# A change to a kernel

A Trainium2 kernel in Tile for eight cores. Each change is traced through the code before it is run; then its result is given, and at the end why.

## The inputs

From the reference program:

~~~python
D_MODEL = 1024
BATCH = 1
SEQ = 512
DEPTH = 2
MIX_WIDTH = D_MODEL
ATTN_HEADS = 8
ATTN_HEAD_DIM = 64
ATTN_DIM = ATTN_HEADS * ATTN_HEAD_DIM
CONV_DIM = D_MODEL // 4
CONV_WIDTH = 3
POOL_WINDOWS = (2, 4, 8, 16)
N_POOL_GROUPS = len(POOL_WINDOWS)
POOL_DIM = D_MODEL // 4
POOL_GD = POOL_DIM // N_POOL_GROUPS
D_FF = 2816
Q_BLOCK = 128
RMS_EPS = 1e-6
SPLIT_SIZES = (ATTN_DIM, ATTN_DIM, ATTN_DIM, CONV_DIM, CONV_DIM, CONV_DIM, POOL_DIM)
IN_PROJ_WIDTH = sum(SPLIT_SIZES)
SPLIT_POINTS = tuple(int(v) for v in np.cumsum(SPLIT_SIZES)[:-1])
kernel_name = "hybrid_sbattn_shortconv_pool_macaron"
_drawn_inputs = setup_float32
def setup_float32(seed: int = 0) -> dict:
    key = jax.random.key(0)
    ks = jax.random.split(key, 11)
    f32 = jnp.float32
    x = jax.random.normal(ks[0], (BATCH, SEQ, D_MODEL), f32)
    norm_g = 1.0 + 0.05 * jax.random.normal(ks[1], (DEPTH, 6, D_MODEL), f32)
    ffn_w_gate = jax.random.normal(ks[2], (DEPTH, 2, D_MODEL, D_FF), f32) * D_MODEL ** -0.5
    ffn_w_up = jax.random.normal(ks[3], (DEPTH, 2, D_MODEL, D_FF), f32) * D_MODEL ** -0.5
    ffn_w_down = jax.random.normal(ks[4], (DEPTH, 2, D_FF, D_MODEL), f32) * D_FF ** -0.5
    w_in = jax.random.normal(ks[5], (DEPTH, D_MODEL, IN_PROJ_WIDTH), f32) * D_MODEL ** -0.5
    conv_w = jax.random.normal(ks[6], (DEPTH, CONV_WIDTH, CONV_DIM), f32) * CONV_WIDTH ** -0.5
    pool_w = jax.random.normal(ks[7], (DEPTH, N_POOL_GROUPS, POOL_GD, POOL_GD), f32) * POOL_GD ** -0.5
    pool_scale = 1.0 + 0.05 * jax.random.normal(ks[8], (DEPTH, POOL_DIM), f32)
    w_out = jax.random.normal(ks[9], (DEPTH, MIX_WIDTH, D_MODEL), f32) * MIX_WIDTH ** -0.5
    return {"x": x, "norm_g": norm_g, "ffn_w_gate": ffn_w_gate, "ffn_w_up": ffn_w_up,
            "ffn_w_down": ffn_w_down, "w_in": w_in, "conv_w": conv_w, "pool_w": pool_w,
            "pool_scale": pool_scale, "w_out": w_out}
def setup_float32(seed=0):
    import zlib
    import numpy as np
    out = dict(_drawn_inputs(seed))
    spreads = {}
    factors = {}
    for name, (base, spread) in spreads.items():
        noise = np.random.default_rng([zlib.crc32(name.encode()), seed]).standard_normal(out[name].shape)
        drawn = base * np.exp(spread * noise) if base else spread * noise
        out[name] = __import__('jax').numpy.asarray(drawn.astype(out[name].dtype))
    for name, factor in factors.items():
        out[name] = (out[name] * factor).astype(out[name].dtype)
    return out
def setup_inputs():
    return {k: jnp.asarray(v).astype(jnp.bfloat16) for k, v in setup_float32(0).items()}
~~~

## The kernel

This version passes the check below. Parts that the changes do not touch are left out, as marked.

~~~python
import numpy as np
import ml_dtypes
from concourse import mybir
import concourse.bass as bass
BF = mybir.dt.bfloat16
F32 = mybir.dt.float32
AF = mybir.ActivationFunctionType
ALU = mybir.AluOpType
GROUPS = [list(range(8))]
CORES = ("core_a", "core_b", "hbm")
D = 1024
SEQ = 512
EPS = 1e-6
RC = 128
NCH = SEQ // RC
F = RC // 8
FTS = (128, 128, 96)
NEG = -1.0e6
RS = 6.75
# ... lines 20 to 30 left out
def _tables():
# ... lines 32 to 34 left out
    ident = (s == q).astype(np.float32)
    ones = np.full((128, 128), RS / D, np.float32)
    mask = np.where(q < s, 0.0, NEG).astype(np.float32)
    common = np.concatenate([ident, ones, mask], 1).astype(bf)
    eps = np.zeros((128, 2, F), np.float64)
    for j, k2 in enumerate((4.0, 1.0)):
        eps[1:, j] = np.float64(bf(8 * k2 * EPS))
        eps[0, j] = D * k2 * EPS - eps[1:, j].sum(0)
    common = np.concatenate([common, eps.reshape(128, 2 * F).astype(bf)], 1)
    bands = []
    for w in (2, 4, 8, 16):
        inside = ((s <= q) & (s > q - w)).astype(np.float32)
        first = inside / np.minimum(q + 1, w) - ident
        diag = inside / w - ident
        prev = ((s - 128) > q - w).astype(np.float32) / w
        bands.append(np.stack([first, diag, prev], 1))
# ... lines 51 to 98 stand in the diff
        self.eng, self.cost, self.deps, self.fn = eng, cost, deps, fn
        self.alloc, self.free, self.ready = alloc, free, ready
        self.users, self.left, self.prio, self.done, self.inst, self.gate = [], 0, 0.0, None, None, None
class Plan:
    SAME = {"PE": 0, "ACT": 130, "DVE": 127, "POOL": 130}
    LAG = {"PE": 197, "ACT": 200, "DVE": 180, "AG": 0, "RS": 0, "LD": 0, "POOL": 200, "OUT": 0, "LD0": 0}
    def __init__(self, rings):
        self.ops, self.rings, self.rank = [], rings, 0
    def add(self, eng, cost, deps, fn, alloc=None, free=None, ready=0):
        deps = [d for d in deps if d is not None]
        op = Op(eng, cost, deps, fn, alloc, free, ready)
        for d in deps:
            d.users.append(op)
        op.marks = getattr(fn, '__name__', '') in ('sig', 'vcopy', 'ev', 'sq0', 'keep', 'atcopy')
        op.left, op.rank = len(deps), self.rank
        self.ops.append(op)
        return op
    def order(self):
        for op in reversed(self.ops):
            lat = {"AG": 1900, "RS": 3200}.get(op.eng, op.cost + 150)
            op.prio = lat + max([u.prio for u in op.users], default=0.0)
# ... lines 120 to 126 stand in the diff
            if op.free is not None:
                frees.setdefault(op.free, []).append(op)
        avail = [op for op in self.ops if op.left == 0]
        out = []
        while avail:
            can, sends = [], 1e12
            for op in [max(avail, key=lambda o: o.score)] if ORDER else avail:
                unit = {"AG": "POOL", "RS": "POOL", "LD": "DMA", "LD0": "DMA"}.get(op.eng, op.eng)
                t = op.ready
                for d in op.deps:
                    t = max(t, d.done + (self.SAME if d.eng == op.eng else self.LAG)[d.eng])
                if op.alloc:
                    tag = op.alloc[0]
# ... lines 140 to 157 left out
            t0 = min(t for t, _ in can)
            t, op = max(((t, op) for t, op in can if t <= t0 + (40 if op.eng in ("PE", "DVE", "ACT") else 0)),
                        key=lambda z: z[1].score)
# ... lines 161 to 195 left out
def act(n):
    return 51 + 0.835 * n
def dve(n):
    return 69 + 1.04 * n
def mm(k, n=128):
    return k * n * 0.516
def kernel(tc, ins, outs):
    nc = tc.nc
    out = outs[0]
    pid = nc.partition_id()
# ... lines 206 to 209 left out
    def name(s):
        uid[0] += 1
        return f"{s}_{uid[0]}"
# ... lines 213 to 217 left out
    with tc.sbuf_pool(name="wts", bufs=1) as wp, tc.sbuf_pool(name="acts", bufs=2) as ap, \
# ... lines 219 to 223 left out
        ident, ones, maskneg = (common[:, j * 128:(j + 1) * 128] for j in range(3))
        epsv = common[:, 384:384 + 2 * F].rearrange("p (a f) -> p a f", f=F)
        graw = wp.tile([96, 128], BF, name="graw")
        xown = wp.tile([64, D], BF, name="xown")
# ... lines 228 to 230 left out
        def ffn_loads(l, i):
            wg = wp.tile([128, 8, 384], BF, name=f"wg{l}{i}")
            wu = wp.tile([128, 8, 384], BF, name=f"wu{l}{i}")
            wd = wp.tile([128, 3, D], BF, name=f"wd{l}{i}")
            nc.gpsimd.memset(wg[:, :, 352:384], 0.0)
            nc.gpsimd.memset(wu[:, :, 352:384], 0.0)
            W["f", l, i] = (wg, wu, wd)
            r = []
            for w, src in ((wg, ins["ffn_w_gate"]), (wu, ins["ffn_w_up"])):
                v = src[l, i].rearrange("(t p) f -> p t f", p=128)
                for h in range(2):
                    r.append([(w[:, 4 * h:4 * h + 4, 0:352], v[:, 4 * h:4 * h + 4, :])])
            r.append([(wd[:, 0, :], ins["ffn_w_down"][l, i, 0:128, :])])
            r.append([(wd[:, 1, :], ins["ffn_w_down"][l, i, 128:256, :]),
                      (wd[0:96, 2, :], ins["ffn_w_down"][l, i, 256:352, :])])
            return r
        def mix_loads(l):
            win = wp.tile([128, 8, 320], BF, name=f"win{l}")
            wo = wp.tile([128, D], BF, name=f"wo{l}")
            wpo = wp.tile([64, D], BF, name=f"wpo{l}")
            pw = wp.tile([32, 64], BF, name=f"pw{l}")
            psc = wp.tile([64, 1], BF, name=f"psc{l}")
            cwr = wp.tile([128, 3], BF, name=f"cwr{l}")
            W["m", l] = (win, wo, wpo, pw, psc, cwr)
            src = ins["w_in"][l].rearrange("(t p) c -> p t c", p=128)
            r, col = [], 0
            for off, n in ((0, 64), (512, 64), (2048, 32), (1536, 32), (1792, 32), (1024, 64), (2304, 32)):
                r.append([(win[:, :, col:col + n], src[:, :, bass.ds(pid * n + off, n)])])
                col += n
            r.append([(wo[0:64, :], ins["w_out"][l, bass.ds(pid * 64, 64), :]),
                      (wo[96:128, :], ins["w_out"][l, bass.ds(pid * 32 + 512, 32), :])])
            r.append([(wpo[:], ins["w_out"][l, bass.ds((pid // 2) * 64 + 768, 64), :]),
                      (pw[:], ins["pool_w"][l, 0]),
                      (psc[:], ins["pool_scale"][l].rearrange("(d o) -> d o", o=1)),
                      (cwr[64:96, :], ins["conv_w"][l, :, bass.ds(pid * 32, 32)].rearrange("k c -> c k"))])
            return r
        def load(piece, gate=None):
            for o, i_ in piece:
                after(nc.sync.dma_start(out=o, in_=i_), gate)
# ... lines 270 to 282 stand in the diff
            Pst[c] = ap.tile([128, RC * (c + 1) + 1], F32, tag=f"P{c}", bufs=1, name=f"P{c}")
            nc.gpsimd.memset(Pst[c][:, RC * (c + 1):RC * (c + 1) + 1], 1.0)
        ub = {}
        for c in range(NCH):
            ub[c] = wp.tile([128, RC + 2], BF, name=f"u{c}")
        nc.gpsimd.memset(ub[0][64:96, 0:2], 0.0)
        def bank(tag, dt=F32):
            return pp.tile([128, 512 if dt == F32 else 1024], dt, tag=tag, bufs=RINGS[tag], name=name(tag))
        RINGS = {"T": 6, "st": 1}
        plan = Plan(RINGS)
        add = plan.add
        I32 = mybir.dt.int32
        def rsq(y, mp, w, v, dep, free=None, cost=None):
            n = cost or dve(F)
            d = add("DVE", n, [dep], lambda: nc.vector.tensor_scalar(
                y().bitcast(I32), mp().bitcast(I32), -0.5, RMAGIC, ALU.mult, ALU.add))
            d = add("DVE", n, [d], lambda: nc.vector.tensor_tensor(w(), y(), y(), op=ALU.mult))
            d = add("DVE", n, [d], lambda: nc.vector.tensor_tensor(w(), w(), mp(), op=ALU.mult))
            d = add("DVE", n, [d], lambda: nc.vector.scalar_tensor_tensor(v(), w(), RB, w(), ALU.add, ALU.mult))
            return add("DVE", n, [d], lambda: nc.vector.scalar_tensor_tensor(y(), v(), RD, y(), ALU.add, ALU.mult), free=free)
        g = wp.tile([128, 12, 8], F32, name="g")
# ... lines 304 to 313 stand in the diff
        ms = [msall[:, c * F:(c + 1) * F] for c in range(NCH)]
        xready, msready = {}, {}
        loaded = {}
        def gather(c, hn, ft):
            def ag():
                nxt = ap.tile([128, 8, 8 * F], BF, tag=f"hT{c}", name=name("hT"))
                with tc.collective(replica_groups=GROUPS, shared_outs=[nxt[:]], sems=1, stream=f"c{c}") as cc:
                    (recv,) = cc.sems
                    inc = cc.remote_dma_broadcast_einops(nxt[:], hn()[:], remote_sem=recv, repeat="R p e -> S p R e")
                    cc.wait_inc(recv, inc, acquire=[nxt[:]])
                hT[c] = (nxt, ft)
            return ag
        def first_norm():
            tmp = {}
            def tr():
                tmp["xp"] = bank("T", BF)[:, 0:512].rearrange("p (t c f) -> p t c f", c=NCH, f=F)
                for t in range(8):
# ... lines 331 to 372 stand in the diff
            pscf = wp.tile([64, 1], F32, name=f"pscf{l}")
            cw = wp.tile([128, 3], F32, name=f"cw{l}")
            dg = wp.tile([128, 3, 32], BF, name=f"dg{l}")
            pwT = wp.tile([64, 32], BF, name=f"pwTs{l}")
            tmp = {}
            def tr():
                tmp["t"] = t = bank("T", BF)
                nc.tensor.transpose(t[0:64, 0:32], pw[:], ident[0:32, 0:32])
            def fold(h):
                def fn():
                    tmp[h] = u = bank("T")
                    nc.tensor.matmul(u[64:96, :], pwT[:], wpo[:, h * 512:(h + 1) * 512], start=True, stop=True)
                return fn
            d0 = add("DVE", 70, fed, lambda: nc.vector.tensor_copy(pscf[:], psc[:]), ready=at)
            d1 = add("DVE", 70, fed, lambda: nc.vector.tensor_copy(cw[64:96, :], cwr[64:96, :]), ready=at)
            ds = [add("DVE", 80, [d1], (lambda j: lambda: nc.vector.tensor_scalar(
                dg[64:96, j, :], ident[64:96, 64:96], cw[64:96, j:j + 1], None, ALU.mult))(j)) for j in range(3)]
            t = add("PE", 60, fed, tr, alloc=("T", f"pwT{l}"), ready=at)
            t = add("DVE", 100, [t, d0], lambda: nc.vector.tensor_scalar(
                pwT[:], tmp["t"][0:64, 0:32], pscf[:], None, ALU.mult), free=("T", f"pwT{l}"))
            es = []
            for h in range(2):
                m = add("PE", 260, [t], fold(h), alloc=("T", f"wpf{l}{h}"))
                es.append(add("ACT", act(512), [m], (lambda h: lambda: nc.scalar.copy(
# ... lines 397 to 403 stand in the diff
        def bc_t(a):
            return a.unsqueeze(1).to_broadcast([128, 8, F])
        def bc_g(n):
            return g[:, n, :].unsqueeze(2).to_broadcast([128, 8, F])
        def project_out(key, c, at, parts, deps):
            tmp, ends = {}, []
            wide = 2 if key == ("f", 1, 1, NCH - 1) else 4
            for t0 in range(0, 8, wide):
                def dn(t0=t0):
                    if "src" not in tmp:
                        tmp["src"] = ap.tile([128, 8, 8, F], BF, tag=f"src{c}", bufs=1, name=name("src"))
                    tmp[t0] = ps = bank("T")[:, 0:wide * RC].rearrange("p (t r) -> p t r", r=RC)
                    ws = parts()
                    for j in range(wide):
                        for k, (w, r) in enumerate(ws):
                            nc.tensor.matmul(ps[:, j, :], w[:, (t0 + j) * 128:(t0 + j + 1) * 128], r,
                                             start=(k == 0), stop=(k == len(ws) - 1))
                def ev(t0=t0):
                    o = tmp["src"][:, :, t0:t0 + wide, :].rearrange("p r t f -> p t r f")
                    return nc.scalar.copy(o, tmp[t0].rearrange("p t (r f) -> p t r f", f=F))
                d = add("PE", mm(wide * (3 if key[0] == "f" else 1)), deps, dn, alloc=("T", (key, t0)), ready=at)
                ends.append(add("ACT", act(wide * RC), [d], ev, free=("T", (key, t0))))
            return tmp, ends
        sigmoids = []
        def ffn(l, i, c):
            key = ("f", l, i, c)
# ... lines 430 to 436 stand in the diff
                        t["g"] = bank("T")[:, 0:3 * RC].rearrange("p (a r) -> p a r", r=RC)
                    for k in range(8):
                        nc.tensor.matmul(v3(t["g"][:, ft, :]), wg[:, k, ft * 128:ft * 128 + 128], hk(c, k),
                                         start=(k == 0), stop=(k == 7))
                return fn
            def up(ft):
                def fn():
                    if ft != 1:
                        t["u", ft] = bank("T")
                    u = t["u", ft // 2 * 2][:, ft % 2 * RC:(ft % 2 + 1) * RC]
                    for k in range(8):
                        nc.tensor.matmul(v3(u), wu[:, k, ft * 128:ft * 128 + 128], hk(c, k),
                                         start=(k == 0), stop=(k == 7))
                return fn
# ... lines 451 to 455 left out
            def mul(a, b):
                def fn():
                    if a == 0:
                        t["h"] = ap.tile([128, 3, RC], BF, tag=f"h{c}", bufs=1, name=name("h"))
                    u = t["u", a][:, 0:(b - a) * RC].rearrange("p (a r) -> p a r", r=RC)
                    nc.vector.tensor_tensor(t["h"][:, a:b], t["sg"][:, a:b], u, op=ALU.mult)
                return fn
            d = arrive[c]
            for ft in range(3):
                d = [add("PE", mm(8), d + lw[0:8], gate(ft), alloc=("T", (key, "g")) if ft == 0 else None, ready=late)]
            s = add("ACT", act(384), d, sig)
            sigmoids.append(s)
            s = add("DVE", dve(384), [s], silu, free=("T", (key, "g")))
# ... lines 469 to 479 stand in the diff
            win, wo, dg, dg_ops, wo_ops = prep[l]
            t = {}
            n = RC * (c + 1)
            if c == 0:
                keys[l] = wp.tile([64, SEQ], BF, tag="kT", name=name("kT"))
            kt = keys[l]
            vt = wp.tile([128, 96], BF, tag=f"vp{c}", name=name("vp"))
            def qk():
                t["qk"] = ps = bank("T")[:, 0:RC]
                for k in range(8):
                    nc.tensor.matmul(v3(ps), win[:, k, 0:128], hk(c, k), start=(k == 0), stop=(k == 7))
            def qcopy():
                t["q"] = ap.tile([64, RC], BF, tag=f"qT{c}", bufs=1, name=name("qT"))
# ... lines 493 to 589 left out
        def exchange(closed, key, c, gpost, gpre, coef, ft):
            srct, src_ops = closed
            t = {}
            xr, m2 = xres[c], ms[c]
# ... lines 594 to 612 left out
            def reduce():
                ps = bank("T")
# ... lines 615 to 617 left out
            def sq0():
                t["pr"] = ap.tile([128, 3, 8, F], BF, tag=f"pr{c}", bufs=1, name=name("pr"))
                return nc.scalar.activation(t["pr"][:, 0], t["red"], AF.Square, scale=1.0 / coef)
# ... lines 621 to 627 left out
            def stat():
                t["st"] = bank("st")[:, 0:3 * F].rearrange("p (j f) -> p j f", f=F)
                t["sm"] = ap.tile([128, 8, F], F32, tag=f"sm{c}", bufs=1, name=name("sm"))
                for k in range(8):
                    nc.tensor.matmul(t["st"][:, 0:nst, :], ones, t["pr"][:, 0:nst, k, :], start=(k == 0), stop=False)
                nc.tensor.matmul(t["st"][:, 0, :], ones, epsv[:, 0 if coef == 0.5 else 1, :], start=False, stop=True)
# ... lines 634 to 636 left out
            def m1():
                return t["st"][:, 0, :]
            st = ("st", (key, "st"))
# ... lines 640 to 655 left out
            def new_hn():
                t["hn"] = ap.tile([128, 8 * F], BF, tag=f"hn{c}", bufs=1, name=name("hn"))
# ... lines 658 to 665 left out
            o_s = add("DVE", dve(128), [o_r1], lambda: nc.vector.tensor_tensor(
                t["fg"][:], t["fg"][:], bc_t(r1()), op=ALU.mult))
            if gpre is None:
                o_hn = add("DVE", dve(128), [o_s, xready[c]], lambda: nc.vector.tensor_tensor(
                    new_hn(), xr[:], t["fg"][:], op=ALU.add))
                def turn():
                    t["tp"] = bank("T", BF)[:, 0:128]
                    nc.tensor.transpose(t["tp"], t["hn"][:], ident)
                def turned():
                    t["hn"] = ap.tile([128, 128], BF, tag=f"hr{c}", bufs=1, name=name("hr"))
# ... lines 676 to 678 left out
            else:
                o_a = add("DVE", 169, [o_st], lambda: nc.vector.reciprocal(a2(), m1()))
                o_a = add("DVE", n, [o_a, o_st], lambda: nc.vector.scalar_tensor_tensor(
                    a2(), t["st"][:, 2, :], RS, a2(), ALU.mult, ALU.mult))
                o_a = add("DVE", n, [o_a, msready[c]], lambda: nc.vector.tensor_tensor(a2(), a2(), m2[:], op=ALU.add))
                o_w = add("DVE", n, [o_r1, o_st], lambda: nc.vector.scalar_tensor_tensor(
                    w2(), t["st"][:, 1, :], 2.0, r1(), ALU.mult, ALU.mult), free=st)
                o_w = add("DVE", n, [o_w, o_a], lambda: nc.vector.tensor_tensor(m2[:], a2(), w2(), op=ALU.add))
                msready[c] = o_w
                o_r2 = rsq(r2, lambda: m2[:], w2, v2, o_w)
                o_x = add("DVE", dve(128), [o_s, xready[c]], lambda: nc.vector.tensor_tensor(xr[:], xr[:], t["fg"][:], op=ALU.add))
                xready[c] = o_x
                o_xg = add("DVE", dve(128), [o_x], lambda: nc.vector.tensor_tensor(t["fg"][:], xr[:], bc_g(gpre), op=ALU.mult))
                o_hn = add("DVE", dve(128), [o_xg, o_r2], lambda: nc.vector.tensor_tensor(
                    new_hn(), t["fg"][:], bc_t(r2()), op=ALU.mult))
            arrive[c] = [add("AG", 60, [o_hn], gather(c, lambda: t["hn"], ft))]
# ... lines 695 to 710 stand in the diff
                elif key[0] == "f":
                    small += [(370, [(o[:, q:q + 512], i_[:, q:q + 512])]) for o, i_ in p for q in (0, 512)]
                elif j < 7:
                    o, i_ = p[0]
                    small += [(370 if o.shape[2] == 64 else 230, [(o[:, q:q + 4, :], i_[:, q:q + 4, :])]) for q in (0, 4)]
                else:
                    small += [(370, [q]) for q in (p[:2] if j == 7 else p[:1])]
            if key[0] == "m":
                small.append((100, pieces[-1][1:]))
# ... lines 720 to 728 stand in the diff
        plan.rank = 0
        for l in range(2):
            for c in range(NCH):
                plan.rank += 1
                exchange(ffn(l, 0, c), (l, 0, c), c, l * 6 + 1, l * 6 + 2, 0.5, False)
            plan.rank += 1
            mix_prep(l, 0, loaded["m", l][14:])
            for c in range(NCH):
                plan.rank += 1
                exchange(mixer(l, c), (l, 1, c), c, l * 6 + 3, l * 6 + 4, 1.0, False)
            for c in range(NCH):
                plan.rank += 1
# ... lines 741 to 744 left out
        junk = wp.tile([128, 512], BF, name="junk")
# ... lines 746 to 763 left out
~~~

## The check

Each version is built for the chip and then run in the instruction-level simulator with its race detector on. The run must end, and the outputs must be finite and agree with the reference within bounds. A version can fail by a data race, a semaphore race, a deadlock, NaN or inf, wrong values, a read of memory that it has not written, or a refusal by the build. The simulator fills memory that was never written with NaN and refuses most reads of bytes that still belong to an earlier tile. Tile gives a tile its slot at its first write; tiles of one tag take their slots in the order in which the code first writes them, while other ready work may be reordered; a deadlock over slots is found when the kernel is built.

## Change 1, to the kernel above

~~~diff
--- before.py
+++ after.py
@@ -51,48 +51,48 @@
     bands = np.stack(bands, 0).repeat(2, 0).astype(bf)
     return common, bands
 ORDER = [int(i) for i in """
-2 3 15 5 4 0 16 6 1 7 11 12 17 8 24 9 23 10 18 13 19 14 20 21 22 25 29 27 140 30 141 142 32 34 145 143 31 146 33 144
-36 147 148 35 260 149 28 261 262 150 263 26 152 264 151 48 220 54 153 37 45 180 154 181 182 185 183 186 184 187 188 41
-221 44 156 155 39 189 222 55 158 157 46 192 49 223 40 50 42 190 224 38 193 47 51 225 191 43 52 159 226 194 160 166 161
-227 167 162 228 168 265 163 229 164 266 165 169 176 230 170 177 171 268 53 232 172 195 196 62 231 173 68 198 174 67
-197 267 175 233 63 178 199 269 179 234 200 206 270 201 207 202 300 208 203 301 204 272 302 303 271 209 205 210 304 216
-311 211 273 217 212 319 213 312 214 313 274 215 315 320 218 314 321 236 235 305 316 322 323 325 306 238 237 317 307
-326 324 318 239 327 308 331 309 246 240 328 332 310 247 241 248 329 242 219 276 275 243 330 244 277 278 333 249 245
-279 334 250 256 61 337 251 64 286 365 252 56 257 338 253 59 287 373 280 254 60 367 288 281 255 366 58 282 258 335 374
-368 283 336 284 259 375 369 289 285 379 290 377 376 339 296 370 291 380 381 371 372 419 297 292 378 385 293 420 382
-423 421 294 386 295 383 298 422 424 384 425 427 433 299 341 387 340 434 435 388 342 426 391 74 428 343 439 436 69 473
-392 70 429 66 440 437 430 72 475 344 474 389 438 71 345 65 476 351 390 346 57 352 441 347 353 75 348 481 486 349 393
-354 442 350 477 487 488 482 431 478 479 361 480 489 492 362 493 490 355 76 483 356 395 394 77 484 491 357 432 73 358
-397 445 396 359 91 485 494 85 360 446 398 363 87 443 495 405 399 364 496 406 444 400 407 498 401 497 402 447 403 408
-499 404 409 415 526 410 500 416 411 527 412 413 528 414 417 531 529 532 530 448 533 449 534 450 451 535 452 536 453
-459 502 501 418 460 454 538 504 503 461 537 455 456 457 82 462 539 458 80 505 463 94 566 469 506 512 540 507 567 464
-513 508 465 514 509 568 466 470 510 467 511 571 569 515 468 522 516 572 471 517 523 573 570 518 542 472 541 519 574
-543 520 544 521 575 545 81 524 578 546 552 525 547 553 548 606 554 549 579 550 555 607 551 90 556 562 86 608 557 84
-563 558 99 576 559 609 560 83 561 88 564 611 610 577 565 612 580 613 614 646 615 647 618 616 97 619 582 79 581 648 78
-583 584 95 617 651 98 649 620 585 652 650 592 653 586 654 686 587 593 655 588 594 687 589 590 595 658 591 93 596 602
-96 621 622 688 597 92 603 623 624 89 659 598 656 109 599 689 111 600 106 601 625 107 604 657 690 605 626 632 660 627
-633 691 628 634 629 630 692 635 631 636 693 642 637 694 726 638 643 695 727 639 640 641 696 105 644 661 662 645 663
-664 698 697 665 104 699 728 112 666 672 110 667 731 673 700 668 729 674 669 732 670 730 733 675 671 734 766 682 735
-767 683 676 736 677 116 678 679 701 115 702 680 738 704 102 703 737 681 108 684 117 705 685 739 768 706 712 707 771
-713 740 708 769 714 709 710 772 711 715 773 770 716 722 806 717 774 807 718 723 719 808 775 101 720 721 113 742 741
-776 100 724 809 744 743 725 778 810 777 745 103 779 811 114 746 752 747 812 753 780 748 754 749 750 813 814 751 861
-815 762 857 755 763 862 847 846 816 756 848 850 859 757 849 858 758 126 759 818 760 131 817 782 761 129 764 781 123
-860 819 784 865 765 783 863 871 851 820 864 785 852 872 873 866 853 786 792 877 787 855 854 874 793 788 867 878 789
-856 794 875 868 790 869 795 911 876 791 796 870 879 797 802 919 912 798 130 880 803 913 124 799 821 883 822 133 800
-920 881 824 823 118 884 801 914 921 125 825 804 882 922 923 805 826 832 915 925 827 924 885 833 926 828 927 916 917
-834 829 965 918 928 830 973 835 831 967 836 966 842 969 837 974 843 838 931 975 970 929 839 132 932 968 976 840 119
-930 887 971 841 127 886 977 844 979 122 933 889 888 978 934 981 845 972 890 980 937 985 891 938 935 897 892 128 982
-936 121 1019 893 138 898 986 894 899 983 939 895 1021 896 1023 1020 984 900 907 901 1022 908 1024 902 987 903 1032
-1027 904 905 988 906 1033 1025 1034 991 989 1028 1026 120 992 137 1038 941 940 136 909 1039 942 1029 990 943 910 1030
-1035 944 993 1031 945 1036 951 946 952 947 1037 953 1072 948 949 950 1073 954 961 955 1040 962 956 1074 957 1041 958
-134 1042 959 1075 960 1077 139 995 994 963 1043 1076 1078 964 996 997 1044 1080 998 1045 1079 999 135 1005 1000 1006
-1100 1046 1001 1081 1002 1007 1101 1003 1008 1004 1102 1009 1015 1010 1105 1016 1011 1103 1012 1082 1013 1104 1014
-1106 1017 1047 1083 1048 1018 1084 1050 1049 1108 1051 1085 1107 1052 1058 1053 1128 1059 1086 1054 1109 1060 1055
-1129 1056 1061 1057 1110 1062 1068 1063 1069 1064 1130 1111 1065 1066 1112 1067 1131 1070 1088 1087 1071 1133 1132
-1113 1089 1134 1114 1090 1091 1135 1092 1136 1157 1093 1094 1137 1158 1095 1096 1138 1097 1159 1115 1116 1098 1139
-1162 1099 1160 1163 1180 1161 1164 1165 1188 1117 1140 1166 1118 1119 1167 1120 1121 1141 1173 1122 1168 1123 1171
-1142 1174 1124 1169 1172 1125 1170 1126 1175 1143 1144 1145 1146 1176 1127 1147 1148 1149 1177 1150 1151 1178 1179
-1152 1189 1181 1153 1182 1154 1183 1155 1184 1185 1186 1156 1187 1190 1191
+3 2 4 5 6 7 0 8 1 9 10 11 12 13 19 21 14 15 20 22 17 24 18 23 25 26 16 27 34 143 28 31 40 29 144 41 37 30 42 32 145 38
+35 33 148 146 149 147 150 36 151 183 152 184 155 39 153 156 49 47 223 48 154 53 55 185 157 188 186 189 187 190 191 224
+192 225 44 195 51 158 159 46 226 161 54 160 193 227 58 196 45 57 50 162 194 56 228 169 43 163 229 170 164 197 171 165
+166 230 167 231 263 168 232 179 264 172 304 180 173 233 303 306 174 307 305 175 52 176 235 177 73 198 199 234 65 178
+201 67 181 200 265 236 182 202 266 268 237 209 203 210 269 204 267 314 211 205 271 206 270 207 316 315 212 208 318 213
+272 214 317 219 275 319 215 71 220 328 61 216 238 239 329 59 217 330 240 273 62 276 218 63 241 331 64 221 242 274 332
+222 322 243 249 333 244 250 277 245 308 320 251 246 323 309 321 247 324 312 248 336 334 325 313 252 368 259 253 260
+335 337 326 254 369 255 310 370 256 327 376 257 311 258 371 75 261 377 372 279 278 382 378 262 281 280 338 383 384 340
+373 339 282 379 374 385 380 341 66 283 80 289 422 375 381 284 342 290 388 285 291 424 386 286 423 287 426 389 387 292
+288 293 425 299 427 294 390 300 436 428 295 430 296 391 429 297 438 437 392 72 431 394 393 79 442 298 344 70 343 301
+443 439 395 302 346 345 440 432 396 347 433 441 434 348 354 349 435 444 355 476 350 445 356 351 352 448 353 478 446
+477 357 364 449 480 358 365 359 447 479 60 360 78 361 397 398 484 481 450 362 489 400 363 482 366 483 491 490 495 399
+496 485 401 486 492 487 402 488 493 367 451 403 452 404 408 494 454 405 409 453 406 410 497 68 411 407 69 455 412 418
+498 74 529 413 419 83 462 77 499 456 414 463 530 457 85 415 500 464 458 76 416 459 501 417 460 82 420 531 461 502 465
+534 421 472 466 532 473 503 535 467 468 533 536 469 537 569 470 538 471 570 474 541 539 505 504 475 542 507 506 571
+540 81 574 572 543 575 573 508 576 577 509 515 609 510 516 511 578 610 512 517 513 518 579 514 87 519 525 93 544 520
+89 545 581 521 86 526 580 522 91 547 523 546 90 611 524 88 582 527 548 612 528 614 583 555 549 556 615 550 613 616 557
+551 617 649 552 618 553 650 558 554 559 565 619 560 566 561 95 562 621 563 94 584 585 620 84 564 587 92 567 586 651
+622 568 588 652 654 623 595 589 596 655 590 653 656 597 591 657 689 592 658 593 690 598 594 599 605 659 600 606 96 601
+97 625 624 661 602 101 627 626 603 660 98 604 628 607 102 662 691 629 635 630 608 636 663 631 694 692 637 632 633 695
+638 693 696 639 634 640 729 697 641 645 730 642 698 643 646 731 644 647 734 732 665 648 735 664 733 666 736 667 737 99
+668 111 738 769 675 100 669 770 676 670 107 677 671 114 672 771 116 673 112 674 108 774 678 113 685 772 679 117 686
+775 773 118 699 104 680 777 103 106 681 120 701 682 110 700 683 105 684 109 687 115 739 702 688 741 703 740 776 742
+809 778 743 810 781 779 705 704 782 707 706 811 780 708 812 814 783 709 715 710 815 813 744 716 711 816 745 712 717
+747 746 713 817 718 714 748 719 818 720 125 749 725 821 119 721 784 785 722 124 726 786 723 122 819 750 755 822 127
+751 724 756 133 752 727 753 757 820 787 728 754 758 765 788 823 759 850 854 766 789 760 795 761 868 790 796 762 791
+797 763 864 792 853 869 764 793 849 767 860 870 865 798 794 871 866 799 862 805 867 800 861 855 768 806 824 880 801
+863 852 851 881 802 858 825 874 872 803 827 826 876 875 856 134 859 828 873 137 877 914 857 829 132 835 804 139 878
+830 918 836 915 807 879 831 916 837 832 808 882 917 833 919 883 838 922 834 928 839 845 886 840 929 846 131 884 930
+923 126 887 920 968 141 924 885 142 931 972 135 921 925 841 970 888 932 969 842 934 843 973 933 971 844 935 847 926
+982 936 927 974 976 937 984 975 983 940 977 938 941 978 988 985 939 980 848 890 889 986 981 989 942 891 979 892 987
+893 1022 894 900 895 901 896 1026 902 897 1023 1024 898 1030 903 899 1027 904 910 1025 905 1031 136 911 1028 990 906
+121 944 1035 907 130 1032 943 129 908 1033 1036 909 123 1037 138 945 1029 128 991 1041 140 994 912 1042 946 992 1038
+995 913 947 993 948 954 1039 949 1034 996 950 955 1040 951 956 1075 952 957 953 1043 958 964 1076 959 965 1044 960
+1045 961 962 1047 1046 963 1077 966 1048 1080 967 998 997 1081 1078 1049 1000 999 1082 1079 1001 1083 1103 1002 1008
+1003 1104 1084 1004 1009 1005 1105 1010 1006 1011 1007 1108 1012 1018 1106 1051 1109 1050 1019 1107 1052 1110 1013
+1053 1087 1014 1111 1015 1112 1016 1054 1017 1088 1113 1020 1061 1055 1021 1062 1056 1063 1085 1057 1114 1058 1059
+1060 1115 1064 1086 1071 1065 1072 1066 1131 1089 1067 1116 1068 1132 1069 1070 1117 1133 1073 1136 1134 1137 1135
+1138 1139 1090 1091 1140 1092 1143 1093 1094 1095 1096 1141 1097 1144 1098 1074 1099 1118 1119 1100 1142 1120 1101
+1121 1122 1123 1160 1145 1124 1125 1161 1126 1127 1162 1102 1128 1165 1163 1166 1129 1183 1164 1167 1130 1191 1168
+1146 1169 1170 1147 1174 1148 1192 1171 1149 1175 1176 1150 1151 1172 1177 1152 1153 1173 1154 1155 1178 1156 1157
+1158 1179 1159 1180 1182 1181 1193 1184 1185 1186 1187 1188 1189 1190 1194
 """.split()]
 class Op:
     def __init__(self, eng, cost, deps, fn, alloc, free, ready):
@@ -120,7 +120,7 @@
         place = {id(self.ops[i]): -j for j, i in enumerate(ORDER)}
         for op in self.ops:
             op.score = place[id(op)] if ORDER else op.prio - 1e6 * op.rank
-        engine = {"PE": 0.0, "ACT": 0.0, "DVE": 0.0, "POOL": 0.0, "DMA": 6000.0, "OUT": 0.0}
+        engine = {"PE": 0.0, "ACT": 0.0, "DVE": 0.0, "POOL": 0.0, "DMA": 8700.0, "OUT": 0.0}
         held = {t: [] for t in self.rings}
         frees = {}
         for op in self.ops:
@@ -270,13 +270,16 @@
         warm = wp.tile([128, 1], F32, name="warm")
         nc.vector.memset(warm[:], 0.0)
         nc.scalar.activation(warm[:], warm[:], AF.Sigmoid)
-        for c in range(NCH):
-            nc.sync.dma_start(out=xown[c * F:(c + 1) * F, :], in_=x[0, bass.ds(pid * F + c * RC, F), :])
+        xin = wp.tile([128, D], BF, name="xin")
+        nc.sync.dma_start(out=xin[:], in_=x[0, 0:RC, :])
         nc.sync.dma_start(out=common[:], in_=common_d[:])
         first = ffn_loads(0, 0)
         load(first[0])
         nc.sync.dma_start(out=graw[:], in_=ins["norm_g"].rearrange("l n (t p) -> (l n t) p", p=128))
-        for piece in first[1:4]:
+        load(first[1])
+        nc.sync.dma_start(out=xown[:].rearrange("(c f) d -> c f d", f=F),
+                          in_=x[0].rearrange("(c r) d -> c r d", r=RC)[:, bass.ds(pid * F, F), :])
+        for piece in first[2:]:
             load(piece)
         Pst = {}
         for c in range(NCH):
@@ -304,10 +307,50 @@
         def gains_t():
             gains_t.ps = gp = bank("T", BF)
             nc.tensor.transpose(gp[:, 0:96], graw[:], ident[0:96, 0:96])
-        gains_ps = add("PE", 100, [], gains_t, alloc=("T", "gains"), ready=4200)
+        gains_ps = add("PE", 100, [], gains_t, alloc=("T", "gains"), ready=4400)
         gains = add("DVE", dve(96), [gains_ps], lambda: nc.vector.tensor_copy(
             g[:].rearrange("p a t -> p (a t)"), gains_t.ps[:, 0:96]), free=("T", "gains"))
         hT, arrive = {}, {}
+        xn = [wp.tile([128, D], BF, name=f"xn{b}") for b in range(1)]
+        ssq = [wp.tile([128, 4], F32, name=f"ssq{b}") for b in range(1)]
+        def chunk_norm(b, at):
+            m, r, w, v = ((lambda j: (lambda: ssq[b][:, j:j + 1]))(j) for j in range(4))
+            junk = {}
+            def sq_a():
+                junk["a"] = ap.tile([128, 512], BF, tag="junka", name=name("ja"))
+                nc.scalar.activation(junk["a"][:], xin[:, 0:512], AF.Square, accum_out=m())
+            def sq_v():
+                junk["v"] = ap.tile([128, 512], BF, tag="junkv", name=name("jv"))
+                nc.vector.tensor_tensor_reduce(junk["v"][:], xin[:, 512:1024], xin[:, 512:1024], 1.0, 0.0,
+                                               ALU.mult, ALU.add, w())
+            da = add("ACT", 620, [], sq_a, ready=at)
+            dv = add("DVE", 610, [], sq_v, ready=at)
+            d = add("DVE", 65, [da, dv], lambda: nc.vector.tensor_tensor(m(), m(), w(), op=ALU.add))
+            d = add("DVE", 65, [d], lambda: nc.vector.tensor_scalar(m(), m(), RS / D, RS * EPS, ALU.mult, ALU.add))
+            d = rsq(r, m, w, v, d)
+            halves = []
+            for h in range(2):
+                halves.append(add("DVE", 230, [d], (lambda h: lambda: nc.vector.tensor_scalar(
+                    xn[b][:, h * 512:(h + 1) * 512], xin[:, h * 512:(h + 1) * 512], r(), None, ALU.mult))(h)))
+            hT[b] = (ap.tile([128, 8, RC], BF, tag=f"hT{b}", name=f"hTi{b}"), None)
+            o_ = hT[b][0]
+            ends = []
+            for t0, t1, eng in ((0, 4, "DVE"), (4, 7, "ACT"), (7, 8, "DVE")):
+                tp = {}
+                def tr(t0=t0, t1=t1, tp=tp):
+                    tp[0] = bank("T", BF)[:, 0:(t1 - t0) * 128].rearrange("p (j q) -> p j q", q=128)
+                    for t in range(t0, t1):
+                        nc.tensor.transpose(tp[0][:, t - t0, :], xn[b][:, t * 128:(t + 1) * 128], ident)
+                tag = ("T", f"fn{b}{t0}")
+                d = add("PE", 90 * (t1 - t0), halves[:1 if t1 <= 4 else 2], tr, alloc=tag)
+                if eng == "DVE":
+                    ends.append(add("DVE", dve(128 * (t1 - t0)), [d, gains], (lambda t0, t1, tp: lambda: nc.vector.tensor_tensor(
+                        o_[:, t0:t1, :], tp[0], g[:, 0, t0:t1].unsqueeze(2).to_broadcast([128, t1 - t0, 128]), op=ALU.mult))(t0, t1, tp), free=tag))
+                else:
+                    for t in range(t0, t1):
+                        ends.append(add("ACT", 251, [d, gains], (lambda t, t0, tp: lambda: nc.scalar.mul(
+                            o_[:, t, :], tp[0][:, t - t0, :], g[:, 0, t:t + 1]))(t, t0, tp), free=tag))
+            arrive[b] = ends
         xall = wp.tile([128, NCH, 8, F], F32, name="xall")
         xres = [xall[:, c] for c in range(NCH)]
         msall = wp.tile([128, NCH * F], F32, name="msall")
@@ -331,42 +374,38 @@
                     nc.tensor.transpose(tmp["xp"][:, t].rearrange("p c f -> p (c f)"),
                                         xown[:, t * 128:(t + 1) * 128], ident[0:64, 0:64])
             tag = ("T", "xp")
-            d_tr = add("PE", 500, [], tr, alloc=tag, ready=2900)
-            for c0, c1 in ((0, 1), (1, NCH)):
-                m = c1 - c0
-                sq = wp.tile([128, 8, m, F], BF, name=f"xsq{c0}")
-                xg = wp.tile([128, m, 8, F], F32, name=f"xg{c0}")
-                rw = wp.tile([128, 4, m * F], F32, name=f"xr{c0}")
-                st = ("st", f"x{c0}")
-                def sq0(c0=c0, c1=c1, sq=sq):
-                    return nc.scalar.activation(sq[:], tmp["xp"][:, :, c0:c1], AF.Square)
-                def xcopy(c0=c0, c1=c1):
-                    return nc.scalar.copy(xall[:, c0:c1].rearrange("p c t f -> p t c f"), tmp["xp"][:, :, c0:c1])
-                def stat(c0=c0, m=m, sq=sq):
-                    tmp[c0] = ps = bank("st")[:, 0:m * F]
-                    for t in range(8):
-                        nc.tensor.matmul(ps, ones, sq[:, t].rearrange("p c f -> p (c f)"), start=(t == 0), stop=False)
-                    nc.tensor.matmul(ps.rearrange("p (c f) -> p c f", f=F), ones,
-                                     epsv[:, 1, :].unsqueeze(1).to_broadcast([128, m, F]), start=False, stop=True)
-                d_sq = add("ACT", act(128 * m), [d_tr], sq0, free=tag)
-                d_x = add("ACT", act(128 * m), [d_tr, d_sq], xcopy, free=tag)
-                d_st = add("PE", 260, [d_sq], stat, alloc=st)
-                n = dve(m * F)
-                y, w, v = ((lambda j, rw=rw: (lambda: rw[:, j]))(j) for j in range(3))
-                d = rsq(y, lambda c0=c0: tmp[c0], w, v, d_st, cost=n)
-                d_ms = add("DVE", n, [d_st], (lambda c0, c1: lambda: nc.vector.tensor_copy(
-                    msall[:, c0 * F:c1 * F], tmp[c0]))(c0, c1), free=st)
-                d_g = add("DVE", dve(128 * m), [d_x, gains], (lambda c0, c1, m, xg: lambda: nc.vector.tensor_tensor(
-                    xg[:], xall[:, c0:c1], g[:, 0, :].unsqueeze(1).unsqueeze(3).to_broadcast([128, m, 8, F]),
-                    op=ALU.mult))(c0, c1, m, xg))
-                for c in range(c0, c1):
-                    hn = wp.tile([128, 8 * F], BF, name=f"xh{c}")
-                    d_h = add("DVE", dve(128), [d, d_g], (lambda c, c0, hn, xg, rw: lambda: nc.vector.tensor_tensor(
-                        hn[:].rearrange("p (t f) -> p t f", t=8), xg[:, c - c0],
-                        rw[:, 0, (c - c0) * F:(c - c0 + 1) * F].unsqueeze(1).to_broadcast([128, 8, F]),
-                        op=ALU.mult))(c, c0, hn, xg, rw))
-                    xready[c], msready[c] = d_x, d_ms
-                    arrive[c] = [add("AG", 60, [d_h], gather(c, lambda hn=hn: hn, False))]
+            st = ("st", "x")
+            sq = wp.tile([128, 8, NCH * F], BF, name="xsq")
+            xg = wp.tile([128, NCH, 8, F], F32, name="xg")
+            rw = wp.tile([128, 3, NCH * F], F32, name="xr")
+            def sq0():
+                return nc.scalar.activation(sq[:], tmp["xp"].rearrange("p t c f -> p t (c f)"), AF.Square)
+            def xcopy():
+                return nc.scalar.copy(xall[:].rearrange("p c t f -> p t c f"), tmp["xp"])
+            def stat():
+                tmp["st"] = ps = bank("st")[:, 0:NCH * F]
+                for t in range(8):
+                    nc.tensor.matmul(ps, ones, sq[:, t], start=(t == 0), stop=False)
+                nc.tensor.matmul(ps.rearrange("p (c f) -> p c f", f=F), ones,
+                                 epsv[:, 1, :].unsqueeze(1).to_broadcast([128, NCH, F]), start=False, stop=True)
+            d_tr = add("PE", 500, [], tr, alloc=tag, ready=5800)
+            d_sq = add("ACT", act(512), [d_tr], sq0, free=tag)
+            d_x = add("ACT", act(512), [d_tr, d_sq], xcopy, free=tag)
+            d_st = add("PE", 260, [d_sq], stat, alloc=st)
+            y, w, v = ((lambda j: (lambda: rw[:, j]))(j) for j in range(3))
+            d = rsq(y, lambda: tmp["st"], w, v, d_st, cost=dve(64))
+            d_ms = add("DVE", dve(64), [d_st, d], lambda: nc.vector.tensor_copy(msall[:], tmp["st"]), free=st)
+            xready[0], msready[0] = d_x, d_ms
+            for c in range(1, NCH):
+                hn = wp.tile([128, 8 * F], BF, name=f"xh{c}")
+                d_g = add("DVE", dve(128), [d_x, gains], (lambda c: lambda: nc.vector.tensor_tensor(
+                    xg[:, c], xall[:, c], g[:, 0, :].unsqueeze(2).to_broadcast([128, 8, F]), op=ALU.mult))(c))
+                d_h = add("DVE", dve(128), [d, d_g], (lambda c, hn: lambda: nc.vector.tensor_tensor(
+                    hn[:].rearrange("p (t f) -> p t f", t=8), xg[:, c],
+                    rw[:, 0, c * F:(c + 1) * F].unsqueeze(1).to_broadcast([128, 8, F]), op=ALU.mult))(c, hn))
+                xready[c], msready[c] = d_x, d_ms
+                plan.rank = c + 1
+                arrive[c] = [add("AG", 60, [d_h], gather(c, lambda hn=hn: hn, False))]
         prep = {}
         def mix_prep(l, at, fed):
             win, wo, wpo, pw, psc, cwr = W["m", l]
@@ -397,7 +436,9 @@
                     wo[64:96, h * 512:(h + 1) * 512], tmp[h][64:96, :]))(h), free=("T", f"wpf{l}{h}")))
             prep[l] = (win, wo, dg, ds, es)
         def hk(c, k):
-            a = hT[c][0]
+            a, ft = hT[c]
+            if ft is None:
+                return a[:, k, :].rearrange("p (r f) -> p r f", f=F)
             return a[:].rearrange("p r (t f) -> p t r f", t=8)[:, k]
         def v3(a):
             return a.rearrange("p (r f) -> p r f", f=F)
@@ -430,7 +471,7 @@
             wg, wu, wd = W["f", l, i]
             t = {}
             late = 5600 if (l, i) == (0, 0) else 0
-            lw = [None] * 16 * (late > 0) + loaded["f", l, i]
+            lw = loaded.get(("f", l, i), [])
             def gate(ft):
                 def fn():
                     if ft == 0:
@@ -469,11 +510,11 @@
             us = []
             d = arrive[c] + d + lw[8:16]
             for ft in range(3):
-                d = [add("PE", mm(8), d, up(ft), alloc=("T", (key, f"u{ft}")) if ft != 1 else None, ready=late and 7500)]
+                d = [add("PE", mm(8), d, up(ft), alloc=("T", (key, f"u{ft}")) if ft != 1 else None, ready=late and 8000)]
                 us += d
             m0 = add("DVE", dve(256), [s, us[1]], mul(0, 2), free=("T", (key, "u0")))
             m1 = add("DVE", dve(128), [m0, us[2]], mul(2, 3), free=("T", (key, "u2")))
-            return project_out(key, c, 0, lambda: [(wd[0:m, k, :], t["h"][0:m, k, :]) for k, m in enumerate(FTS)], [m0, m1] + lw[16:])
+            return project_out(key, c, late and 10200, lambda: [(wd[0:m, k, :], t["h"][0:m, k, :]) for k, m in enumerate(FTS)], [m0, m1] + lw[16:])
         keys = {}
         def mixer(l, c):
             key = ("m", l, c)
@@ -695,16 +736,16 @@
         def final(c):
             add("OUT", 0, arrive[c], lambda: nc.sync.dma_start(
                 out=out[0, c * RC:(c + 1) * RC, :].rearrange("(r f) (t q) -> (f t) r q", f=F, q=128), in_=hT[c][0][:]))
+        plan.rank = 1
+        chunk_norm(0, 2850)
         first_norm()
         at, spacing = 9000, 300
-        for plan.rank, key, pieces in ((0.5, ("f", 0, 0), first), (1.5, ("m", 0), mix_loads(0)), (5.5, ("f", 0, 1), ffn_loads(0, 1)),
+        for plan.rank, key, pieces in ((1.5, ("m", 0), mix_loads(0)), (5.5, ("f", 0, 1), ffn_loads(0, 1)),
                                        (9.5, ("f", 1, 0), ffn_loads(1, 0)), (13.5, ("m", 1), mix_loads(1)),
                                        (18.5, ("f", 1, 1), ffn_loads(1, 1))):
             loaded[key] = []
             small = []
             for j, p in enumerate(pieces):
-                if key == ("f", 0, 0) and j < 4:
-                    continue
                 if key[0] == "f" and j < 4:
                     o, i_ = p[0]
                     small += [(270, [(o[:, q:q + 1, :], i_[:, q:q + 1, :])]) for q in range(4)]
@@ -720,9 +761,6 @@
             if key == ("m", 0):
                 small.append((280, [(band[:], bands_d[bass.ds(pid, 1)].rearrange("o p k q -> p (o k) q"))]))
             for cost, p in small:
-                if plan.rank < 1:
-                    loaded[key].append(add("LD0", cost, arrive[1][0].deps, (lambda p: lambda: load(p, arrive[1][0].deps[0].inst))(p)))
-                    continue
                 loaded[key].append(add("LD", cost, [], (lambda p: lambda gate: load(p, gate))(p), ready=at))
                 at += spacing
         plan.rank = 0
~~~

### Trace

1. The diff, hunk by hunk.
 - `ORDER`: a new list whose last index is 1194, where it was 1191.
 - `engine`: the planner's DMA start goes from 6000 to 8700.
 - Loads: new `xin` [128, 1024] BF; one DMA fills `xown` through `"(c f) d -> c f d"`; all six `first` pieces are loaded up front.
 - `chunk_norm`: `xn`, `ssq`, tags `junka` and `junkv`, one `hT0` tile, and three T banks.
 - `first_norm`: four chunks share one `sq0`, `xcopy`, `stat` and `rsq`; gathers remain for c = 1..3.
 - `hk`: a branch for `ft is None`.
 - `ffn`: `lw = loaded.get(..., [])` and new ready times.
 - Tail: calls `chunk_norm(0, 2850)`; the LD0 branch goes.

2. Does `ORDER` match the operation count? `chunk_norm` adds 2 + 2 + 5 + 2 + 3 + 5 = 19. The old `first_norm` had 1 + 2·10 + 4·2 = 29 and the new one has 10 + 3·3 = 19. The LD0 operations were 2 + 4 = 6. The net is 19 − 10 − 6 = +3, so 1192 becomes 1195, indices 0 to 1194. `place[id(op)]` is consistent with that count. Loads take 40 to 142 (19 + 66 + 18 = 103), so the first gate is 143.

3. Is the first order usable? It begins `3 2 4 5 6 7 0 8 1 9 10 11 12 13 19 21 14 15 20 22 17 24 18 23 25 26 16 27 34 143`. Transposes are 13, 15 and 19; their evictions are 14, 16 to 18 and 20; `xp` is 21. Gains are 0 and 1 and precede every eviction. The T tiles in use reach at most four of six: `fn00`, `fn07`, `xp`, `fn04`. Gate 143 comes after 14, 16, 17, 18 and 20. The single `st` bank is written by 24 and released after 30, `d_ms`, which depends on `[d_st, d]`. No slot cycle shows.

4. Does `chunk_norm` compute the norm that gather used to deliver? `da` writes `ssq[:, 0]`, and `dv` writes `ssq[:, 2]`, the column of `w`. Their sum goes to column 0, then `RS / D` and `RS * EPS` are applied. The old path multiplied squares by `ones` = RS/D and added `epsv[:, 1]`, whose column sum is D·EPS, giving RS·EPS. The two agree. `rsq` writes column 1, then 2, then 3, then 1; column 2 has been consumed by then. All operands are SBUF, at partition 0, F32 for the accumulators. `xin` is written by its own DMA before either read.

5. Is the layout of `hT[0]` right? Transposing `xn[:, t*128:(t+1)*128]` gives rows d, columns 0..127 as rows of x. `a[:, k, :].rearrange("p (r f) -> p r f", f=F)` makes row = 16r + f. The gathered tile gives core r, row f, the same row since core r owns rows 16r onward. Gain `g[:, 0, t]` is per partition, as wanted. `(0,4)`, `(4,7)`, `(7,8)` cover t = 0..7. PSUM inputs: one per DVE instruction, with `g` in SBUF. This closes.

6. What of the removed gather on stream `c0`? All eight cores drop it alike, and its increment and wait lived together in `gather`. `hT0` keeps one [128, 8, 128] tile in that place, with two buffers. The later gather replaces `hT[0]` when emitted, after the FFN that depends on it.

7. Does the `xown` DMA address correctly? The source is [4, 16, 1024] with strides RC·D, D, 1. The destination is split over c (step 16 partitions) and f (step 1 partition). The Trainium skill's DMA page warns that an SBUF-side DMA pattern whose non-leading dim steps whole partitions builds and runs but takes the partition from dim 0 only. Here f is such a dim, although (c f) itself is one uniform step of 64 partitions. Whether the builder folds or splits it before issue is not in the printed lines. This stays an open risk: if applied literally, only partitions 0, 16, 32 and 48 would be filled and `tr` would read unwritten rows.

8. Does the merged `first_norm` preserve the layouts? `xp` is `"p (t c f)"`, thus [128, 8, 4, 16] with offset 64t + 16c + f. `sq` is [128, 8, 64] with `(c f)` joined, which fits. `stat` sums `sq[:, t]` over t and yields 64 columns c·16 + f, matching `msall`. The epsilon operand is broadcast [128, 4, 16], matching.

9. The copy into `xall` needs care. `xall` is [128, NCH, 8, F], offset 128c + 16t + f. The old line put the destination through `"p c t f -> p t c f"` so that it walked t, c, f like `xp`. The new line reads `nc.scalar.copy(xall[:].rearrange("p c t f -> p c t f"), tmp["xp"])`. Does that still permute? The right side names the same order as the left, so the destination walks c, t, f contiguously as [128, 4, 8, 16] while the source walks t, c, f as [128, 8, 4, 16]. Both have 512 elements per partition.

10. Running it by hand: stream element 0..15 is source (t 0, c 0), landing at (c 0, t 0), right. Element 16 is source (t 0, c 1) and lands at (c 0, t 1). Element 128 is source (t 2, c 0) and lands at (c 1, t 0). Element 511 is (t 7, c 3) to (c 3, t 7), right. Most blocks are misplaced, mixing chunks and feature blocks.

11. Who reads it? `xg[:, c]` uses `xall[:, c]` for c = 1..3, so the gathered normalised chunks are scrambled, while `rw` comes from the correct squares. `xres[c]` is also the residual stream for every chunk, chunk 0 included. The values stay finite, since all 512 positions are written, but the output follows a wrong residual. A shape check in the builder would turn this into a refusal; the Trainium skill does not say that such a check exists, and an element count alone agrees.

12. Remaining places. `lw` is empty for (0, 0), so slices `lw[0:8]` and `lw[16:]` are empty lists; Tile orders the reads of `wg`, `wu` and `wd` behind their DMAs. The ready times are planner figures. New space is about 8 KiB per partition against roughly 100 KiB of weights, so no sum is needed.

13. Weighing. The misplaced `xall` copy is certain on every schedule and corrupts the residual of all chunks. A refusal over the differing 4-D shapes comes second, and the partition split of the `xown` DMA third. The forecast is finite but wrong outputs.

Verdict before the run: it gives wrong values (chance of passing: 22 in 100).

### Result

The version read memory that it had not written, or went out of bounds.

~~~text
concourse.bass_interp.WorkerFailure: Worker process crashed during simulation: 1 (exit code 1), 2 (exit code 1), 3 (exit code 1), 4 (exit code 1), 5 (exit code 1), 6 (exit code 1), 7 (exit code 1), 8 (exit code 1)
Worker 1 raised ValueError: xown_114: access pattern [[16384, 4], [1, 16384]] at element offset 0, with 2-byte elements, spans bytes [0, 32768) of each partition, counted from the tensor's first byte there, but the tensor's bytes there are [0, 2048). On trn2 a run past the end does not wrap into the next partition: it lands on whatever is allocated after the tensor in the same one. Keep the access inside the tensor, or allocate one tensor that covers the whole range
(The other workers' errors are in this exception's `raised`, and on stderr.)
~~~

## Trying a fix

Step 7 of the trace found this. In `[[16384, 4], [1, 16384]]` the 4 is `c`, stepping 16 rows of 1024; the 16384 is `f` joined with `d`. One DMA per `c` keeps rows in dim 0, inside the 2048 bytes.

~~~diff
--- before.py
+++ after.py
@@ -278,6 +278,6 @@
         nc.sync.dma_start(out=graw[:], in_=ins["norm_g"].rearrange("l n (t p) -> (l n t) p", p=128))
         load(first[1])
-        nc.sync.dma_start(out=xown[:].rearrange("(c f) d -> c f d", f=F),
-                          in_=x[0].rearrange("(c r) d -> c r d", r=RC)[:, bass.ds(pid * F, F), :])
+        for c in range(NCH):
+            nc.sync.dma_start(out=xown[c * F:(c + 1) * F, :], in_=x[0, bass.ds(pid * F + c * RC, F), :])
         for piece in first[2:]:
             load(piece)
~~~

Four DMAs fill partitions 0 to 63 of `xown`, each with 16 rows of 2048 bytes, before `tr` reads them. No operation of the plan is added, so the 1195 entries of `ORDER` still match, and no space is taken. The build was already past. What weighs against it is a second fault, hidden until now, in values or in the shared `hT0` slots, which chunk 0 first fills locally. Chance of passing: 82 in 100.

The patched version passed the check.

The pass confirms that splitting the `xown` load cures the fault, and that no second fault in values or in the `hT0` slots follows; the patched version was not run on a chip. The patch gives up only the merging of the four `xown` loads into one DMA; the single DMA for `xin` and the rest of the change stay. No order is added, and the printed lines show no other place to mend.

## Why change 1 failed

The deciding rule is that the partition comes from dim 0 only and later dims run on inside that partition; the run's message and the Trainium skill's DMA page both give it. Before the change each load went into `xown[c * F:(c + 1) * F, :]`, whose dim 0 was the 16 partitions and whose later dim stayed within one row.

The fault would also exist on a chip: the skill page reports, measured on trn2, that such a pattern builds, runs and writes unrelated SBUF bytes.

The trace in hindsight. Step 7 reached the place and the rule, then left it "an open risk" because "Whether the builder folds or splits it before issue is not in the printed lines". The printed shapes sufficed: f is a non-leading dim stepping one whole partition, which the skill page warns against. Folding f into d does not mend it.

Step 9 is false. It misquotes `xcopy`: the added line reads `"p c t f -> p t c f"`, so the destination walks t, c, f like `xp`, as the old line did. The misplaced copies of steps 10 and 11 therefore do not occur. The patched version keeps that line and its values agreed. Step 13 ranked the invented fault first and the real one third.

Step 3's "at most four" T tiles is loose: by its quoted order, `fn00` is freed by 14 before 15 takes `fn04`, so three are held.

To carry over. When several DMAs into row blocks of an SBUF tile are merged into one, write out the SBUF-side step and count per dim: only dim 0 may step partitions, and the later dims must fit inside one row (a destination walked through a DGE shape register is exempt from the first).
